# A change to a kernel

A Trainium2 kernel in raw Bass. Each change is traced through the code before it is run; then its result is given, and at the end why.

## The inputs

From the reference program:

~~~python
D_MODEL = 1024
BATCH = 1
SEQ = 512
DEPTH = 1
D_MIX = D_MODEL
C_CONV = D_MIX // 2
C_POOL = D_MIX - C_CONV
CONV_HEADS = 8
CONV_WIDTH = 31
POOL_WINDOWS = (2, 4, 8, 16)
N_POOL_GROUPS = len(POOL_WINDOWS)
POOL_GROUP = C_POOL // N_POOL_GROUPS
D_IN = 2 * C_CONV + C_POOL
D_FF = ((8 * D_MODEL // 3 + 255) // 256) * 256
RMS_EPS = 1e-6
LN_EPS = 1e-5
DEPTH_2 = 2
CHUNK = 64
Q_BLOCK = 128
N_A_LAYERS = DEPTH_2 // 2
N_B_LAYERS = DEPTH_2 - N_A_LAYERS
HEAD_DIM = 64
FOX_HEADS = D_MODEL // HEAD_DIM
DIFF_HEADS = D_MODEL // (2 * HEAD_DIM)
DIFF_V_DIM = 2 * HEAD_DIM
D_FF_2 = 2816
CONV_WIDTH_2 = 3
ROPE_THETA = 10000.0
RMS_EPS_2 = 1e-5
DN_ALPHA = (2 * DEPTH_2) ** 0.25
DN_BETA = (8 * DEPTH_2) ** -0.25
_drawn_inputs = setup_inputs
def setup_inputs(seed=0):
    out = dict(first_inputs(seed))
    for name, value in second_inputs(seed + 1).items():
        if name != "x":
            out[name + "_2"] = value
    return out
def setup_inputs(seed=0):
    import zlib
    import numpy as np
    out = dict(_drawn_inputs(seed))
    spreads = {}
    factors = {'b_in': 5.846, 'ln_b': 5.491, 'b_subln_g_2': 8.0, 'ffn_conv_b_2': 6.331}
    for name, (base, spread) in spreads.items():
        noise = np.random.default_rng([zlib.crc32(name.encode()), seed]).standard_normal(out[name].shape)
        drawn = base * np.exp(spread * noise) if base else spread * noise
        out[name] = __import__('jax').numpy.asarray(drawn.astype(out[name].dtype))
    for name, factor in factors.items():
        out[name] = (out[name] * factor).astype(out[name].dtype)
    return out
~~~

## The kernel

This version passes the check below. Parts that the changes do not touch are left out, as marked.

~~~python
from contextlib import ExitStack, contextmanager
import numpy as np
import concourse.bass as bass
from concourse import mybir
P = 128
S = 512
D = 1024
DT = D // P
QT = S // P
C_CONV = 512
CT = C_CONV // P
TAPS = 31
# ... lines 13 to 16 left out
HEAD = 64
FOX_HEADS = D // HEAD
CHUNK = 64
KEYS = S - P
# ... lines 21 to 24 left out
UNITS = DT
# ... lines 26 to 34 left out
AX_X = mybir.AxisListType.X
OPEN = 1
# ... lines 37 to 42 left out
STAGES = {}
# ... lines 44 to 48 left out
    STAGES[_name] = (_item, _turn)
# ... lines 50 to 85 left out
class Nth:
# ... lines 87 to 92 left out
    def times(self, m, k=0):
        return Nth(self.base * m + k, self.it, self.per * m)
    def n(self, k=0):
        return self.base + k if isinstance(self.it, int) else self.it * self.per + (self.base + k)
    def slot(self, size):
        assert self.per % size == 0
        return self.base % size
    def round(self, size, k=0):
        if isinstance(self.it, int):
            return self.base // size + k
        assert self.per % size == 0
        return self.it * (self.per // size) + (self.base // size + k)
class Chain:
    def __init__(self, eng, sem):
        self.eng, self.sem, self.count, self.it, self.per = eng, sem, 0, None, 0
    def did(self, ins):
        ins.then_inc(self.sem, 1)
        self.count += 1
    def sync(self, but=0):
        if self.it is None:
            self.eng.wait_ge(self.sem, self.count - but)
        else:
            self.eng.wait_ge(self.sem, self.it * self.per + self.count)
    def link(self, ins):
        self.did(ins)
        self.sync()
    @contextmanager
    def loop(self, times, per, first=0):
# ... lines 121 to 125 left out
        self.count, self.it = start + per * (times - first), None
def two_blocks(nc, A, out):
    ctx = ExitStack()
    with ctx:
        def sb(name, shape, dt=F32, stack=None):
            return (stack or ctx).enter_context(nc.sbuf_tensor(name, shape, dt))
        def pb(name, dt=F32):
            return ctx.enter_context(nc.psum_tensor(name, [P, 512], dt))
        def sem(name):
            return ctx.enter_context(nc.semaphore(name))
# ... lines 136 to 149 left out
        identr = sb("identr", [P, P], F32R)
        ident = identr.bitcast(F32)
        masks = sb("masks", [P, 2, P], F32R)
        work = sb("work", [P, 6, S])
        small = sb("small", [P, 108])
# ... lines 155 to 186 left out
        hid = sb("hid", [P, 2, S], stack=ffn)
        ffn.close()
        att = ExitStack()
        VH = sb("VH", [P, 2, S], F32R, stack=att)
        VL = sb("VL", [P, 2, S], F32R, stack=att)
        PTH = sb("PTH", [P, 2, QT * KEYS + S - P], F32R, stack=att)
        PTL = sb("PTL", [P, 2, QT * KEYS + S - P], F32R, stack=att)
        OH = sb("OH", [P, DT, S], F32R, stack=att)
        OL = sb("OL", [P, DT, S], F32R, stack=att)
        pmap = sb("pmap", [P, 4, S], stack=att)
        fox = ExitStack()
        wf, wf_h, wf_l = (x.rearrange("p (k h) -> p k h", h=FOX_HEADS)
                          for x in (pmap[:, 0, 0:DT * FOX_HEADS], PTH[:, 0, 0:DT * FOX_HEADS], PTL[:, 0, 0:DT * FOX_HEADS]))
        QX = sb("QX", [P, 2, 2, S], F32R, stack=fox)
        QB = sb("QB", [P, 2, 2, S], F32R, stack=fox)
        KX = sb("KX", [P, 2, S], F32R, stack=fox)
# ... lines 203 to 211 stand in the diff
        att.close()
        vt = work[:, 0, :]
        rot_sin = work[:, 1, :]
        qk = work[:, 2, :]
# ... lines 216 to 221 stand in the diff
        g_row, b_row = (last_rows[:, 2 * i:2 * i + 2, :].rearrange("p a s -> p (a s)") for i in range(2))
        shift_rows = [last_rows[:, 4 + i, :] for i in range(4)]
        x_last = work[:, 4, :]
        lam_row = [small[0:1, 40:42], small[0:1, 42:44], small[0:1, 44:45]]
        bank = [pb("bank0"), pb("bank1")]
        sc = [pb("score0"), pb("score1")]
# ... lines 228 to 230 left out
        wide_rstd, wide_mean = [sc[0], tb[0]], [sc[1], tb[1]]
        halves_of = [bank, ob]
        banks = bank + ob + sc
        y_bank = [sc[1], tb[1], tb[1], ob[0], ob[0], sc[1], sc[1], bank[0]]
# ... lines 235 to 245 left out
        bank_read = sems("bank_read", 2)
# ... lines 247 to 250 left out
        dv = sem("dv")
# ... lines 252 to 281 left out
        h_lo = sems("h_lo", 2)
        g_act = sem("g_act")
        ff_lin = sems("ff_lin", 2)
        gate_done = sem("gate_done")
        gate_a, gate_b = sem("gate_a"), sem("gate_b")
# ... lines 287 to 293 stand in the diff
        v_hi = sem("v_hi")
        qk_hi = sem("qk_hi")
        qk_lo = sem("qk_lo")
        s_done = sems("s_done", 2)
# ... lines 298 to 339 left out
        def rows_of_map(m):
            return [slice(HEAD * h + 32 * m, HEAD * h + 32 * m + 32) for h in range(2)]
# ... lines 342 to 345 left out
        def first_unit(u):
            return isinstance(u.it, int) and u.base == 0
# ... lines 348 to 353 left out
        def weave_units(Fori, part, apart=0):
            part(Nth(0), None)
            part(Nth(1), Nth(0))
            with Fori(0, (UNITS - 2) // 2 - apart) as it:
                for j in range(2):
                    part(Nth(2 + j, it, 2), Nth(1 + j, it, 2))
            for u in range(UNITS - 2 * apart, UNITS):
                part(Nth(u), Nth(u - 1))
            part(None, Nth(UNITS - 1))
        block = ctx.enter_context(nc.Block())
        @block.sync
        def _(sp):
# ... lines 366 to 387 left out
            for name, (r, n) in ROWS0.items():
                if name == "g_mix":
                    continue
                src = A[name]
                if len(src.shape) == 1:
                    src = src.rearrange("(t p) -> t p", p=P)
                else:
                    src = src.rearrange("l (t p) -> (l t) p", p=P)
# ... lines 396 to 437 left out
            def pack_k(u):
                turn = STAGES["qkv1"][1] + 4 * u + 1
                sp.wait_ge(bank_read[1], turn // 2 + 1)
                for e in range(2):
                    r = slice(HEAD * e, HEAD * e + HEAD)
                    sp.dma_start(KX[0:HEAD, e, :].bitcast(F32), part_l[1][r, :].bitcast(F32)).then_inc(k_packed[e], 16)
                    sp.dma_start(KX[HEAD:P, e, :].bitcast(F32), part_h[1][r, :].bitcast(F32)).then_inc(k_packed[e], 16)
                    sp.dma_start(KB[0:HEAD, e, :].bitcast(F32), part_h[1][r, :].bitcast(F32)).then_inc(k_packed[e], 16)
            def pack_bias(u):
                if u == 0:
                    sp.wait_ge(cc_ready, 2)
                else:
                    for c in range(2):
                        sp.wait_ge(s_done[c], 4 * u)
                for e in range(2):
                    for lo in range(2):
                        h = 32 * lo + 2 * u + e
                        sp.dma_start(KB[HEAD + lo:HEAD + lo + 1, e, :].bitcast(F32), CC[h:h + 1, :].bitcast(F32)).then_inc(k_packed[e], 16)
            def fox_load(u, j):
                g = Nth(STAGES["qkv1"][0] + 4 * u + j)
                c = j if j < 2 else 2
                src = a_in[:, :, c * D + u * P:c * D + (u + 1) * P]
# ... lines 460 to 463 left out
            def load_gates():
                sp.wait_ge(item_done, STAGES["qkv1"][0])
                sp.dma_start(wf[:, :, :], a_in[:, :, 3 * D:3 * D + FOX_HEADS]).then_inc(wf_in, 16)
                sp.dma_start(small[0:FOX_HEADS, 48:49], A["a_b_f_2"].rearrange("o h -> h o")).then_inc(wf_in, 16)
            for n in range(4 * UNITS + 8):
# ... lines 469 to 483 left out
                elif n >= 4 * UNITS:
                    c = n - 4 * UNITS
# ... lines 486 to 488 left out
            def halves_in(g, lower, upper):
                sp.wait_ge(w_lo, g.times(2).n(2 * (1 - RAW)))
                sp.dma_start(raw[:, g.slot(RAW), :, 0:HEAD], lower).then_inc(first_map[g.slot(RAW)], 16)
                sp.dma_start(raw[:, g.slot(RAW), :, HEAD:P], upper).then_inc(w_landed[g.slot(RAW)], 16)
            def diff_load(u, j):
                g = Nth(STAGES["qkv2"][0] + 4 * u + j)
                if j < 2:
                    w = (b_q, kv_w[:, :, 0:D])[j]
                    halves_in(g, w[:, :, u * HEAD:(u + 1) * HEAD], w[:, :, D // 2 + u * HEAD:D // 2 + (u + 1) * HEAD])
                else:
                    load(g, kv_w[:, 4 * (j - 2):4 * (j - 1), D + u * P:D + (u + 1) * P], 4)
# ... lines 500 to 514 stand in the diff
                for b in range(4):
                    r = 0 if b >= 2 else 32
                    sp.dma_start(rope[32 * b:32 * b + 32, 1, :], A["rope"][1][r:r + 32, :]).then_inc(rope_in, 16)
                sp.dma_start(lamr[:, :], A["b_lambda_2"].rearrange("o a d -> o (a d)")).then_inc(rope_in, 16)
            for n in range(4 * UNITS + 8):
# ... lines 520 to 522 left out
                if n < 4 * UNITS:
                    diff_load(*divmod(n, 4))
                else:
                    c = n - 4 * UNITS
                    g, w = Nth(STAGES["out2"][0] + c), b_out[:, :, c * P:(c + 1) * P]
                    load(g, w)
                if 0 <= u < UNITS and j == 0:
# ... lines 530 to 532 left out
            sp.wait_ge(item_done, STAGES["down2"][0])
            sp.dma_start(g_row, A["ln_ffn_g_2"][1:2, :].broadcast_to([P, D])).then_inc(rows_wide, 16)
            sp.dma_start(b_row, A["ln_ffn_b_2"][1:2, :].broadcast_to([P, D])).then_inc(rows_wide, 16)
            ov = out[0].rearrange("(q p) d -> p q d", p=P)
            for i, n in enumerate(Y_ORDER):
                q, half = divmod(n, 2)
                sp.wait_ge(y_done, i + 1)
                sp.dma_start(ov[:, q, half * S:(half + 1) * S], yout[:, n, :]).then_inc(y_out, 16)
            sp.wait_ge(y_out, 16 * 2 * QT)
        @block.gpsimd
        def _(pool):
            own = Chain(pool, gv)
            def low(g, kt=DT, turned=False, of=range(2), count=1):
                s = g.slot(SLOTS)
                for half in of:
# ... lines 548 to 552 left out
                    pool.wait_ge(w_hi, g.times(2).n(half + 1) if len(of) == 2 else count)
                    pool.tensor_tensor(wl, x, wh, ALU.subtract).then_inc(w_lo, 1)
# ... lines 555 to 566 left out
            pool.memset(masks[:, :, :].bitcast(F32), 0.0).then_inc(consts, 1)
# ... lines 568 to 571 left out
            pool.memset(masks[0:CHUNK, 1, CHUNK:P].bitcast(F32), MASKED).then_inc(consts, 1)
# ... lines 573 to 580 left out
            def lows_of_halves(m, follower):
                for h in range(2):
                    c = slice(h * HALF, (h + 1) * HALF)
                    for t, n in TILES_OF_HALF:
                        src = pairs_of[(DT * h + t) // 2 % 3][:, t % 2:t % 2 + n, :] if m == 1 else xres[:, t:t + n, c]
# ... lines 586 to 598 left out
            def pooled(i):
# ... lines 600 to 602 left out
                src, d, side = ppad[:, i, :], 1, 0
                while d < w:
                    dst = psums[:, side, :]
                    own.link(pool.tensor_tensor(dst[:, PAD:], src[:, PAD:], src[:, PAD - d:PAD + S - d], ALU.add))
                    src, d, side = dst, 2 * d, 1 - side
# ... lines 608 to 610 left out
            for n in range(12):
# ... lines 612 to 625 left out
                if n == 9:
                    pool.wait_ge(u_hi, 1)
                    pool.tensor_tensor(u_l[:, :], upad[:, PE_TILE, :], u_h[:, :].bitcast(F32), ALU.subtract).then_inc(u_lo, 1)
            def mixed_low(i):
                pool.wait_ge(pool_hi, i + 1)
                pool.tensor_tensor(XL[:, CT + i, :], mixp[:, i % 2, :], XH[:, CT + i, :].bitcast(F32),
                                   ALU.subtract).then_inc(pool_lo, 1)
# ... lines 633 to 638 left out
            for c in range(CT):
                pool.wait_ge(cv_hi, c + 1)
                pool.tensor_tensor(XL[:, c, :], vconv[:, c, :], XH[:, c, :].bitcast(F32),
                                   ALU.subtract).then_inc(cv_lo, 1)
# ... lines 643 to 652 left out
            def lows_of_hidden(name, layer):
                with pool.Fori(0, FT // 2) as it:
                    for j in range(2):
# ... lines 656 to 660 left out
                        pool.tensor_tensor(HL[:, bass.ds(it * 2 + j, 1), :], hid[:, j:j + 1, :],
                                           HH[:, bass.ds(it * 2 + j, 1), :].bitcast(F32), ALU.subtract).then_inc(h_lo[j], 1)
# ... lines 663 to 670 left out
            pool.tensor_tensor(wf_l[:, :, :], wf[:, :, :], wf_h[:, :, :].bitcast(F32), ALU.subtract).then_inc(wf_split, 1)
# ... lines 672 to 674 left out
            with pool.Fori(1, UNITS) as it:
# ... lines 676 to 679 left out
            lows_of_halves(3, "gu1")
            lows_of_hidden("gu1", 1)
            lows_of_down("down1")
            lows_of_halves(4, "qkv2")
            def sub_low(u):
# ... lines 685 to 709 stand in the diff
                    low(Nth(STAGES["out2"][0] + 2))
                else:
                    next_low(iu, 0)
                if not first_unit(au):
                    sub_low(au + -1)
                if iu is None:
# ... lines 716 to 726 stand in the diff
            for i in range(4, DT + 2):
                low(Nth(STAGES["out2"][0] + i))
            lows_of_halves(5, "gu2")
            lows_of_hidden("gu2", 2)
            lows_of_down("down2", True)
        @block.tensor
        def _(pe):
# ... lines 734 to 750 left out
            def bank_free(u):
                pe.wait_ge(bank_read[u.slot(2)], u.round(2))
# ... lines 753 to 1005 left out
            def mixer_ready(k):
                n = NORMS.index("conv")
                if k == CT + 2:
                    pe.wait_ge(rstd_ready, stat(n))
                    widen(sc[0], rstd, range(QT)).then_inc(rstd_wide, 1)
                    pe.wait_ge(shift_ready, centred_stat(n))
                    widen(sc[1], mean, range(QT)).then_inc(mean_wide, 1)
# ... lines 1013 to 1025 left out
            def unit_steps(name, u):
                turn0 = STAGES[name][1]
                item0 = STAGES[name][0]
                for tile in range(3):
                    for k in range(DT):
# ... lines 1031 to 1035 left out
                        step(u.times(4, item0 + part), tile % 2, XH, XL, k - kk, kk, UNIT[part],
                             part < 3, part != 2, tile < 2 and name == "qkv2")
# ... lines 1038 to 1045 left out
            def turn_v(name, u):
                pe.wait_ge(bank_read[0], u.times(4, STAGES[name][1] + 2).round(2, 1))
                bank_free(u.times(4, STAGES[name][1] + 3))
                for q in range(QT):
                    mm = pe.transpose(bank[1][:, q * P:(q + 1) * P], vt[:, q * P:(q + 1) * P], ident[:, :])
                mm.then_inc(v_turned, 1)
            def score(n, used, slot, i):
# ... lines 1053 to 1062 stand in the diff
                pe.wait_ge(ex[c], used.n() + OPEN)
                pe.matmul(sc[c][:, k], QX[:, slot, e, q], KX[:, e, k], start=True, stop=False)
                pe.matmul(sc[c][:, k], QB[0:HEAD + 2, slot, e, q], KB[0:HEAD + 2, e, k], start=False, stop=False)
                pe.matmul(sc[c][:, q], identr[:, :], masks[:, 0, :], start=False, stop=True).then_inc(s_done[c], 1)
            def turn_map(b, used, src, i):
                pe.wait_ge(pn[b], used.n(1))
                pe.wait_ge(pt_l[b], used.n() + OPEN)
                for j in range(i + 1):
                    mm = pe.transpose(tb[b][:, j * P:(j + 1) * P], src[:, j * P:(j + 1) * P], ident[:, :])
                mm.then_inc(t_done[b], 1)
            def attend(e, slot, turn):
                pe.wait_ge(o_read[e], turn.n() + OPEN)
                for j in range(QT):
                    mm = product(ob[e][:, j * P:], VH[:, slot, j * P:(j + 1) * P], VL[:, slot, j * P:(j + 1) * P],
                                 *(x[:, e, j * (KEYS + P):j * KEYS + S] for x in (PTH, PTL)), j == 0, j == QT - 1)
# ... lines 1078 to 1091 left out
            def out_steps(name, ready, pairs, scored):
                g, u = STAGES[name]
                for j, k in pairs:
# ... lines 1095 to 1097 left out
                    if k == 0 and j >= 2:
                        pe.wait_ge(ex[j - 2], scored + OPEN)
                    step(Nth(g + j), j if j < 2 else 2 + j, OH, OL, 0, k, DT, True, True)
                    yield
            def fox_slot(u):
                slot = u.slot(2)
                def work_of(sl):
# ... lines 1105 to 1115 left out
                    if sl >= 10:
                        e = sl - 10
                        pe.wait_ge(pt_l[e], u.times(4, 4).n() + OPEN)
                        pe.wait_ge(bank_read[1], u.times(4, STAGES["qkv1"][1] + 3).round(2, 1))
                        attend(e, slot, u)
                return work_of
            def fox_part(iu, au):
                if au is None:
                    unit_steps_fed("qkv1", 2)
                elif iu is None:
                    def ready(k):
                        for e in range(2):
                            pe.wait_ge(o_read[e], k + 1 + OPEN)
# ... lines 1129 to 1142 left out
            def diff_slot(u):
                slot = u.slot(2)
                first = 4 * UNITS
                def work_of(sl):
                    if sl == 1 and first_unit(u):
                        pe.wait_ge(lam_a, 1)
                        pe.matmul(tb[0][:, 0:1], ones[0:1, :], lam_row[2], start=True, stop=True).then_inc(lam_b, 1)
                    if sl == 3 and first_unit(u):
                        pe.wait_ge(lam_d, 1)
                    if sl == 1 and not first_unit(u):
                        turn_v("qkv2", u)
                    if sl == 2 and not (isinstance(u.it, int) and u.base == 0):
                        mean_square(u + -1)
# ... lines 1156 to 1162 stand in the diff
                        turn_map(i % 2, u.times(2, first + i // 2), pmap[:, 2 * (i % 2), :], i)
                    if sl == 11:
                        for b in range(2):
                            pe.wait_ge(pt_l[b], u.times(2, first + 2).n() + OPEN)
                        pe.wait_ge(bank_read[1], u.times(4, STAGES["qkv2"][1] + 3).round(2, 1))
                        attend(0, slot, u + UNITS)
# ... lines 1169 to 1174 left out
            def diff_part(iu, au):
                if au is None:
                    unit_steps_fed("qkv2", 4)
                elif iu is None:
                    def ready(k):
                        pe.wait_ge(sub_lo, k + 1 + OPEN)
# ... lines 1181 to 1185 left out
                    weave(unit_steps("qkv2", iu), diff_slot(au), FIRST_DIFF_STEPS, DT, lambda: turn_v("qkv2", au))
                else:
                    weave(unit_steps("qkv2", iu), diff_slot(au), DIFF_STEPS)
# ... lines 1189 to 1193 left out
        def _(act):
            own = Chain(act, av)
            def high(g, kt=DT, turned=False, of=range(2)):
                s = g.slot(SLOTS)
                act.wait_ge(w_landed[g.slot(RAW)], g.round(RAW, 1) * 16)
                if not (isinstance(g.it, int) and g.base < SLOTS):
                    act.wait_ge(item_done, g.n(1 - SLOTS))
                for half in of:
# ... lines 1202 to 1205 left out
                    act.activation(wh, x, ACT.Copy).then_inc(w_hi, 1)
# ... lines 1207 to 1212 left out
            def norm_in_halves(m, follower=None, gain=None):
# ... lines 1214 to 1224 left out
                def scaled(h, p, tiles=range(2)):
# ... lines 1226 to 1228 left out
                    for t in (2 * p + j for j in tiles):
                        at_t = t + (DT if m > 4 else 0)
                        act.wait_ge(x_centred, centred_tile(m, h, t) + 1)
                        act.activation(xres[:, t, c], xres[:, t, c], ACT.Identity, bias=pcol(f"ln_{gain}_b_2", at_t),
                                       scale=pcol(f"ln_{gain}_g_2", at_t)).then_inc(xn_ready, 1)
# ... lines 1234 to 1237 left out
                def tops(h, p, tiles=range(2)):
# ... lines 1239 to 1241 left out
                    for t, w in TILES_OF_HALF:
# ... lines 1243 to 1245 left out
                        src = pairs_of[(DT * h + t) // 2 % 3][:, t % 2:t % 2 + w, :] if m == 1 else xres[:, t:t + w, c]
# ... lines 1247 to 1319 left out
            for n, (kind, c) in enumerate(IN_ORDER):
# ... lines 1321 to 1335 left out
                if 3 <= n < 7:
                    act.wait_ge(taps_split, 2)
                    for j in range((n - 3) * DIAG_CHUNK, min((n - 2) * DIAG_CHUNK, TAPS)):
                        act.activation(dg_h[:, j, :], ident[:, :], ACT.Copy,
                                       scale=tap_h[:, j:j + 1].bitcast(F32)).then_inc(diag_h, 1)
# ... lines 1341 to 1416 left out
            def value_out(name, iu):
                act.wait_ge(item_done, iu.times(4, STAGES[name][0] + 4).n())
                src = ob[1 if name == "qkv1" else 0] if first_unit(iu) else bank[0]
                act.activation(vt[:, :], src[:, :], ACT.Copy).then_inc(bank_read[0], 1)
            def unit_high(name, iu, j):
                turned = j >= 2 and name == "qkv2" and not last_unit(iu)
                if turned:
                    act.wait_ge(first_map[j - 2], iu.times(16, 16).n(16))
                high(iu.times(4, STAGES[name][0] + j + 2), (UNIT[2:] + UNIT[:2])[j], turned)
            SLOT_OF_ITEM = (4, 8, 10, 12)
            def fox_part(iu, au):
                for sl in range(13):
                    if au is not None:
# ... lines 1430 to 1436 left out
                        if sl >= 11:
# ... lines 1438 to 1442 left out
                            act.activation(OH[r, at(au), :], ob[e][r, :].rearrange("p (a s) -> p a s", a=1), ACT.Copy).then_inc(o_hi, 1)
                    if iu is None and sl in SLOT_OF_ITEM[:2]:
                        high(Nth(STAGES["out1"][0] + 2 + SLOT_OF_ITEM.index(sl)))
                    if iu is not None and sl in SLOT_OF_ITEM:
                        j = SLOT_OF_ITEM.index(sl)
                        if j < 2:
                            act.wait_ge(item_done, iu.times(4, STAGES["qkv1"][0] + j + 1).n())
                            if au is not None:
                                for packed, count in ((q_packed, 6),) if j == 0 else ((k_packed[0], 5), (k_packed[1], 5)):
                                    act.wait_ge(packed, iu.times(16 * count).n())
                            act.activation(part_h[j], bank[j][:, :], ACT.Copy,
                                           scale=1.0 if j else HEAD ** -0.5).then_inc(qk_hi, 1)
# ... lines 1455 to 1467 left out
            def conv_hidden(name, layer):
                warm(ACT.Silu)
                def hidden(it, j):
                    g = Nth(STAGES[name][0] + 2 * j, it, 4)
                    for side, dst in ((0, act_g), (1, hid)):
                        act.wait_ge(item_done, g.n(1 + side))
                        if side == 0:
                            act.wait_ge(hid_ready[j], Nth(FT * (layer - 1) + j, it, 2).round(2) + OPEN)
                        else:
                            act.wait_ge(h_lo[j], Nth(FT * layer + j, it, 2).round(2) + OPEN)
                        n = it * 2 + (j + FT * side)
                        act.activation(dst[:, j, :], ff_banks(it, j)[side][:, :], ACT.Identity, bias=ff_par(layer - 1, 3, n),
                                       scale=ff_par(layer - 1, 2, n)).then_inc(ff_lin[side], 1)
                        high(g + side + 3)
                    act.wait_ge(bank_read[0], Nth(STAGES[name][1] + 2 * j, it, 4).round(2, 1))
                    act.activation(act_g[:, j, :], act_g[:, j, :], ACT.Silu).then_inc(g_act, 1)
                    act.wait_ge(hid_ready[j], Nth(FT * (layer - 1) + j, it, 2).round(2, 1) + OPEN)
                    act.activation(HH[:, bass.ds(it * 2 + j, 1), :], hid[:, j:j + 1, :], ACT.Copy).then_inc(h_hi, 1)
# ... lines 1486 to 1493 left out
            norm_in_halves(4, "qkv2", "ffn")
            def sub_root(u):
                act.wait_ge(sub_var, u.n(1))
                act.activation(osq[:, :], ob[1][:, :], ACT.Ln, bias=small[:, 46:47], scale=1.0 / P).then_inc(sub_ln, 1)
                act.wait_ge(sub_ln, u.n(1))
                act.activation(osq[:, :], osq[:, :], ACT.Exp, scale=-0.5).then_inc(sub_rs, 1)
            def sub_high(u):
# ... lines 1501 to 1508 stand in the diff
                if au is None:
# ... lines 1510 to 1520 stand in the diff
                    if sl == 2:
                        value_hi(1, au)
                        if before is not None:
                            sub_root(before)
# ... lines 1525 to 1529 left out
                    if sl == 4 and before is not None:
                        sub_high(before)
                    if iu is None and sl in HIGH_AT[:2]:
                        high(Nth(STAGES["out2"][0] + 2 + HIGH_AT.index(sl)))
                    if iu is not None:
# ... lines 1535 to 1538 left out
                    if sl == 12:
# ... lines 1540 to 1542 left out
                        act.wait_ge(o_done[0], au.n(UNITS + 1))
                        act.wait_ge(sub_lo, au.n() + OPEN)
                        act.activation(osb[:, :], ob[0][:, :], ACT.Copy).then_inc(o_read[0], 1)
                        act.wait_ge(o_read[0], au.n(UNITS + 1) + OPEN)
# ... lines 1547 to 1560 left out
            for h in range(2):
# ... lines 1562 to 1568 left out
                act.activation(x_last[:, c], xres[:, DT - 1, c], ACT.Copy, scale=pcol("ln_ffn_g_2", 2 * DT - 1)).then_inc(x_scaled, 1)
                root(n, h)
        @block.vector
        def _(dve):
            own = Chain(dve, dv)
            def add_squares(x, count):
                own.link(dve.tensor_tensor(tmp[0], x, x, ALU.mult))
                dve.tensor_tensor(ssq, ssq, tmp[0], ALU.add).then_inc(*count)
# ... lines 1577 to 1588 left out
            def moments(n, width, eps, h=None):
# ... lines 1590 to 1593 left out
                count = stat(n, h or 0)
# ... lines 1595 to 1665 left out
            def counted(per):
                return lambda first, times: own.loop(times, per)
# ... lines 1668 to 1710 left out
            def taps(c, a, b):
                for j in range(a, b):
# ... lines 1713 to 1715 left out
                    if j == 0:
                        ins = dve.tensor_scalar(part, upad[:, c, 0:S], tap(0, c), pcol("b_dw", c), ALU.mult, ALU.add)
                    elif j == 1:
                        ins = dve.tensor_scalar(part, upad[:, c, 1:1 + S], tap(1, c), None, ALU.mult)
                    else:
                        ins = dve.scalar_tensor_tensor(out=vconv[:, c, :] if j == TAPS - 2 else part, in0=upad[:, c, j:j + S],
# ... lines 1722 to 1801 left out
            def residual(name, items_of_tile, factor, gain, in_place=False):
# ... lines 1803 to 1817 left out
                if name in ("out1", "out2"):
# ... lines 1819 to 1824 left out
                    def add_up(t):
# ... lines 1826 to 1830 left out
                        to = (ssum, ssq) if t == DT - 3 else (sum_banks[0][:, :], sum_banks[1][:, :])
# ... lines 1832 to 1896 left out
            def fox_part(iu, au):
                for sl in range(13):
                    if au is not None:
# ... lines 1900 to 1913 left out
                        if sl >= 11:
# ... lines 1915 to 1917 left out
                            dve.tensor_tensor(OL[r, at(au), :], ob[e][r, :].rearrange("p (a s) -> p a s", a=1),
                                              OH[r, at(au), :].bitcast(F32), ALU.subtract).then_inc(o_read[e], 1)
                    if iu is not None and sl in (4, 8):
                        j = sl // 4 - 1
                        dve.wait_ge(qk_hi, iu.times(2, j).n(1))
                        dve.scalar_tensor_tensor(out=part_l[j], in0=bank[j][:, :], scalar=1.0 if j else HEAD ** -0.5,
                                                 in1=part_h[j].bitcast(F32), op0=ALU.mult,
                                                 op1=ALU.subtract).then_inc(bank_read[j], 1)
# ... lines 1926 to 1929 left out
            def conv_hidden(name, layer):
                def hidden(it, j):
                    h = Nth(FT * (layer - 1) + j, it, 2)
                    for side, dst in ((0, act_g), (1, hid)):
                        n = it * 2 + (j + FT * side)
                        src = ff_banks(it, j)[side]
# ... lines 1936 to 1939 left out
                        dve.scalar_tensor_tensor(
                            out=dst[:, j, 2:], in0=src[:, 0:S - 2], scalar=ff_par(layer - 1, 0, n),
                            in1=dst[:, j, 2:], op0=ALU.mult, op1=ALU.add).then_inc(bank_read[side], 1)
                    dve.wait_ge(bank_read[1], Nth(STAGES[name][1] + 2 * j + 1, it, 4).round(2, 1))
# ... lines 1944 to 1953 left out
            def make_lambda():
                for k in range(2):
                    own.link(dve.tensor_tensor(lamr[:, 2 * k * HEAD:(2 * k + 1) * HEAD], lamr[:, 2 * k * HEAD:(2 * k + 1) * HEAD],
                                               lamr[:, (2 * k + 1) * HEAD:(2 * k + 2) * HEAD], ALU.mult))
                    ins = dve.tensor_reduce(lam_row[0][:, k:k + 1], lamr[:, 2 * k * HEAD:(2 * k + 1) * HEAD], AX_X, ALU.add)
                    if k == 0:
                        own.link(ins)
                    else:
                        ins.then_inc(lam_c, 1)
                dve.wait_ge(lam_c, 2)
                own.link(dve.tensor_tensor(lam_row[2], lam_row[1][:, 0:1], lam_row[1][:, 1:2], ALU.subtract))
                dve.tensor_scalar(lam_row[2], lam_row[2], LAMBDA_INIT, None, ALU.add).then_inc(lam_a, 1)
                dve.wait_ge(lam_b, 1)
                dve.tensor_copy(small[:, 49:50], tb[0][:, 0:1]).then_inc(lam_d, 1)
                dve.wait_ge(lam_d, 1)
            def head_scaled(u):
                dve.wait_ge(sub_rs, u.n(1))
                dve.scalar_tensor_tensor(out=osb[:, :], in0=osb[:, :], scalar=small[:, 47:48], in1=osq[:, :],
# ... lines 1972 to 1991 stand in the diff
                    dve.wait_ge(ex[c], au.times(4, 4 * UNITS + i).n(1) + OPEN)
                    own.did(dve.reciprocal(small[:, 8 + m + c:9 + m + c], small[:, 4 + m + c:5 + m + c]))
                own.sync()
                own.link(dve.tensor_tensor(small[:, 9 + m:10 + m], small[:, 9 + m:10 + m], small[:, 49:50], ALU.mult))
                own.link(dve.tensor_scalar(pmap[:, m + 1, 0:k], pmap[:, m + 1, 0:k], small[:, 9 + m:10 + m], None, ALU.mult))
                dve.scalar_tensor_tensor(out=pmap[:, m, 0:k], in0=pmap[:, m, 0:k], scalar=small[:, 8 + m:9 + m],
                                         in1=pmap[:, m + 1, 0:k], op0=ALU.mult, op1=ALU.subtract).then_inc(pn[i % 2], 1)
            def diff_part(iu, au):
# ... lines 2000 to 2006 stand in the diff
                    if sl == 2:
                        value_lo(1, au)
                    if sl < 8:
                        row_max(sl, au.times(4, first + sl // 2))
                    if sl == 3 and not first_unit(au):
                        head_scaled(au + -1)
                    if iu is not None and sl in (5, 9):
                        rope_products(iu, (sl - 5) // 4)
                    if sl in (2, 4, 6, 8):
                        combine(au, sl // 2 - 1)
# ... lines 2017 to 2023 stand in the diff
            residual("out2", 1, ALPHA, "attn")
            conv_hidden("gu2", 2)
            residual("down2", len(DOWN), ALPHA, "ffn")
TAP_LOADS = 1 + 8
CONSTS = 3 + 2 * CT + 2 + PAD + 1 + 2
def rope_tables():
# ... lines 2030 to 2032 left out
    return np.stack([np.concatenate([cos, cos, cos, cos]), np.concatenate([-sin, sin, -sin, sin])])
# ... lines 2034 to 2049 left out
~~~

## The check

Each version is built for the chip and then run in the instruction-level simulator with its race detector on. The run must end, and the outputs must be finite and agree with the reference within bounds. A version can fail by a data race, a semaphore race, a deadlock, NaN or inf, wrong values, a read of memory that it has not written, or a refusal by the build. The simulator fills memory that was never written with NaN and refuses most reads of bytes that still belong to an earlier tile.

## Change 1, to the kernel above

~~~diff
--- before.py
+++ after.py
@@ -203,9 +203,10 @@
         KB = sb("KB", [P, 2, S], F32R, stack=fox)
         fox.close()
         dif = ExitStack()
-        QKH = sb("QKH", [P, 2, 2, S], F32R, stack=dif)
-        QKL = sb("QKL", [P, 2, 2, S], F32R, stack=dif)
-        QHZ, QLZ = (x[:, 1, 0:2 * S].rearrange("p (c s) -> p c s", c=2) for x in (PTH, PTL))
+        QD = sb("QD", [P, 2, 2, S], F32R, stack=dif)
+        QZ = sb("QZ", [P, 2, 2, S], F32R, stack=dif)
+        KD = PTH[:, 1, 0:2 * S].rearrange("p (c s) -> p c s", c=2)
+        QL = PTL[:, 1, 0:S]
         rope = sb("rope", [P, 2, S], stack=dif)
         lamr = sb("lamr", [1, 4 * HEAD], stack=dif)
         dif.close()
@@ -216,6 +217,7 @@
         osb = work[:, 3, :]
         osq = work[:, 4, :]
         CC = work[:, 5, :].bitcast(F32R)
+        rot_k = work[:, 5, :]
         gate_z, gate_e, gate_one = (pmap[0:FOX_HEADS, i, :] for i in (1, 2, 3))
         part_h = [work[:, 1 + j, :].bitcast(F32R) for j in range(2)]
         part_l = [work[:, 3 + j, :].bitcast(F32R) for j in range(2)]
@@ -287,7 +289,8 @@
         bias_ones = sem("bias_ones")
         q_packed, k_packed = sem("q_packed"), sems("k_packed", 2)
         hid_ready = sems("hid_ready", 2)
-        roped = sem("roped")
+        roped, bank_roped = sem("roped"), sem("bank_roped")
+        q_top, k_top, k_low = sem("q_top"), sem("k_top"), sem("k_low")
         zeros_ready, q_padded = sem("zeros_ready"), sem("q_padded")
         cc_ready = sem("cc_ready")
         v_turned = sem("v_turned")
@@ -500,15 +503,17 @@
             def pad_q(u):
                 if u == 0:
                     sp.wait_ge(zeros_ready, 2)
-                else:
-                    for c in range(2):
-                        sp.wait_ge(s_done[c], 4 * (UNITS + u))
-                slot, lo_count = u % 2, 2 * u + 1
-                for z, x, ready, count in ((QHZ, QKH, qk_hi, 2 * UNITS + lo_count), (QLZ, QKL, qk_lo, lo_count + OPEN)):
-                    sp.wait_ge(ready, count)
-                    for c in range(2):
-                        for r in rows_of_map(c):
-                            sp.dma_start(z[r, c, :].bitcast(F32), x[r, slot, 0, :].bitcast(F32)).then_inc(q_padded, 16)
+                slot = u % 2
+                own_rows, other_rows = [rows_of_map(c) for c in range(2)], [rows_of_map(1 - c) for c in range(2)]
+                sp.wait_ge(q_top, 2 * u + 2)
+                for r, o in zip(own_rows[1], other_rows[1]):
+                    sp.dma_start(QD[o, slot, 1, :].bitcast(F32), QD[r, slot, 1, :].bitcast(F32)).then_inc(q_padded, 16)
+                sp.wait_ge(qk_lo, u + 1 + OPEN)
+                for r, o in zip(own_rows[0], other_rows[0]):
+                    sp.dma_start(QD[o, slot, 0, :].bitcast(F32), QD[r, slot, 0, :].bitcast(F32)).then_inc(q_padded, 16)
+                for c in range(2):
+                    for r in own_rows[c]:
+                        sp.dma_start(QZ[r, slot, c, :].bitcast(F32), QL[r, :].bitcast(F32)).then_inc(q_padded, 16)
             def load_rope():
                 sp.wait_ge(item_done, STAGES["qkv2"][0])
                 sp.dma_start(rope[:, 0, :], A["rope"][0]).then_inc(rope_in, 16)
@@ -685,25 +690,21 @@
                 pool.wait_ge(sub_hi, u.n(1))
                 pool.tensor_tensor(OL[:, at(u), :], osb[:, :].rearrange("p (a s) -> p a s", a=1),
                                    OH[:, at(u), :].bitcast(F32), ALU.subtract).then_inc(sub_lo, 1)
-            for x in (QHZ, QLZ):
-                pool.memset(x.bitcast(F32), 0.0).then_inc(zeros_ready, 1)
-            def rope_sum(iu, j):
-                pool.wait_ge(bank_read[j], iu.times(4, STAGES["qkv2"][1] + j).round(2, 1))
+            def rope_sum(iu):
+                pool.wait_ge(bank_read[0], iu.times(4, STAGES["qkv2"][1]).round(2, 1))
                 pool.tensor_tensor(qk[:, :], qk[:, :], rot_sin[:, :], ALU.add).then_inc(roped, 1)
-            def rope_low(iu, j):
-                pool.wait_ge(qk_hi, iu.times(2, 2 * UNITS + j).n(1))
-                pool.tensor_tensor(QKL[:, iu.slot(2), j, :], qk[:, :], QKH[:, iu.slot(2), j, :].bitcast(F32),
-                                   ALU.subtract).then_inc(qk_lo, 1)
+            def rope_low(iu):
+                pool.wait_ge(q_top, iu.times(2).n(1))
+                pool.wait_ge(q_padded, iu.times(128).n())
+                pool.tensor_tensor(QL[:, :], qk[:, :], QD[:, iu.slot(2), 0, :].bitcast(F32), ALU.subtract).then_inc(qk_lo, 1)
             def next_low(iu, j):
                 low(iu.times(4, STAGES["qkv2"][0] + j + 2), (UNIT[2:] + UNIT[:2])[j], j >= 2 and not last_unit(iu))
             def unit_lows(iu, au):
                 if au is None:
                     next_low(iu, 1)
-                    rope_sum(iu, 0)
                     next_low(iu, 2)
-                    rope_low(iu, 0)
-                    rope_sum(iu, 1)
-                    rope_low(iu, 1)
+                    for slot in range(2):
+                        pool.memset(QZ[:, slot].bitcast(F32), 0.0).then_inc(zeros_ready, 1)
                     next_low(iu, 3)
                     return
                 if iu is None:
@@ -716,11 +717,9 @@
                     low(Nth(STAGES["out2"][0] + 3))
                 else:
                     next_low(iu, 1)
-                    rope_sum(iu, 0)
-                    rope_low(iu, 0)
+                    rope_sum(iu)
+                    rope_low(iu)
                     next_low(iu, 2)
-                    rope_sum(iu, 1)
-                    rope_low(iu, 1)
                     next_low(iu, 3)
             weave_units(pool.Fori, unit_lows, 1)
             sub_low(Nth(UNITS - 1))
@@ -1053,10 +1052,10 @@
                 c = n % 2
                 q, k = slice(i * P, (i + 1) * P), slice(0, (i + 1) * P)
                 pe.wait_ge(ex[c], used.n() + OPEN)
-                pe.matmul(sc[c][:, k], QLZ[:, c, q], QKH[:, slot, 1, k], start=True, stop=False)
-                pe.matmul(sc[c][:, k], QHZ[:, c, q], QKH[:, slot, 1, k], start=False, stop=False)
-                pe.matmul(sc[c][:, k], QHZ[:, c, q], QKL[:, slot, 1, k], start=False, stop=False)
-                pe.matmul(sc[c][:, q], identr[:, :], masks[:, 1, :], start=False, stop=True).then_inc(s_done[c], 1)
+                pe.matmul(sc[c][:, k], QD[:, slot, c, q], KD[:, c, k], start=True, stop=False)
+                pe.matmul(sc[c][0:CHUNK, i * P + CHUNK:(i + 1) * P], identr[0:CHUNK, 0:CHUNK], masks[0:CHUNK, 1, CHUNK:P],
+                          start=False, stop=False)
+                pe.matmul(sc[c][:, k], QZ[:, slot, c, q], KD[:, c, k], start=False, stop=True).then_inc(s_done[c], 1)
             def score_packed(n, used, slot, i):
                 c, e = n % 2, n % 2
                 q, k = slice(i * P, (i + 1) * P), slice(0, (i + 1) * P)
@@ -1156,7 +1155,9 @@
                     if sl < 8:
                         if sl == 0:
                             pe.wait_ge(q_padded, u.times(128).n(128))
-                            pe.wait_ge(qk_lo, u.times(2, 2).n() + OPEN)
+                            pe.wait_ge(k_low, u.n(1))
+                        if sl == 1:
+                            pe.wait_ge(bank_read[1], u.times(4, STAGES["qkv2"][1] + 1).round(2, 1))
                         score(sl, u.times(4, first + sl // 2), slot, sl // 2)
                     if sl in (4, 6, 8, 10):
                         i = sl // 2 - 2
@@ -1501,8 +1502,16 @@
                 act.wait_ge(sub_n, u.n(1))
                 act.activation(OH[:, at(u), :], osb[:, :].rearrange("p (a s) -> p a s", a=1), ACT.Copy).then_inc(sub_hi, 1)
             def rope_hi(iu, j):
-                act.wait_ge(roped, iu.times(2, j + 1).n())
-                act.activation(QKH[:, iu.slot(2), j, :], qk[:, :], ACT.Copy).then_inc(qk_hi, 1)
+                if j == 0 and first_unit(iu):
+                    act.wait_ge(bank_roped, 1)
+                elif j == 0:
+                    act.wait_ge(roped, iu.n())
+                else:
+                    act.wait_ge(bank_roped, iu.n(2))
+                src = bank[j] if j or first_unit(iu) else qk
+                for c in range(2):
+                    to = KD[:, c, :] if j else QD[:, iu.slot(2), c, :]
+                    act.activation(to, src[:, :], ACT.Copy).then_inc(k_top if j else q_top, 1)
             HIGH_AT = (3, 5, 8)
             def diff_part(iu, au):
                 first = 4 * UNITS
@@ -1510,11 +1519,11 @@
                     unit_high("qkv2", iu, 1)
                     unit_high("qkv2", iu, 2)
                     rope_hi(iu, 0)
+                    rope_hi(iu, 1)
+                    unit_high("qkv2", iu, 3)
+                    value_out("qkv2", iu)
                     act.wait_ge(lam_c, 1)
                     act.activation(lam_row[1], lam_row[0], ACT.Exp).then_inc(lam_c, 1)
-                    value_out("qkv2", iu)
-                    rope_hi(iu, 1)
-                    unit_high("qkv2", iu, 3)
                     return
                 before = None if first_unit(au) else au + -1
                 for sl in range(13):
@@ -1972,20 +1981,44 @@
                                          op0=ALU.mult, op1=ALU.mult).then_inc(sub_n, 1)
             def rope_products(iu, j):
                 scale = 1.0 if j else HEAD ** -0.5
+                in_bank = j == 1 or first_unit(iu)
                 dve.wait_ge(item_done, iu.times(4, STAGES["qkv2"][0] + j + 1).n())
-                dve.wait_ge(qk_lo, iu.times(2, j).n() + OPEN)
-                own.did(dve.scalar_tensor_tensor(out=qk[:, :], in0=bank[j][:, :], scalar=scale, in1=rope[:, 0, :],
-                                                 op0=ALU.mult, op1=ALU.mult))
+                if not in_bank:
+                    dve.wait_ge(qk_lo, iu.n() + OPEN)
+                    own.did(dve.scalar_tensor_tensor(out=qk[:, :], in0=bank[j][:, :], scalar=scale, in1=rope[:, 0, :],
+                                                     op0=ALU.mult, op1=ALU.mult))
+                rot = rot_k if in_bank else rot_sin
                 for h in range(2):
                     of, to = slice(HEAD * h, HEAD * h + HEAD), slice(HEAD - HEAD * h, P - HEAD * h)
-                    if h:
+                    if h and not in_bank:
                         own.sync()
-                    ins = dve.scalar_tensor_tensor(out=rot_sin[to, :], in0=bank[j][of, :], scalar=scale, in1=rope[of, 1, :],
+                    ins = dve.scalar_tensor_tensor(out=rot[to, :], in0=bank[j][of, :], scalar=scale, in1=rope[of, 1, :],
                                                    op0=ALU.mult, op1=ALU.mult)
-                    if h:
+                    if h and not in_bank:
                         ins.then_inc(bank_read[j], 1)
                     else:
                         own.did(ins)
+                if in_bank:
+                    own.sync()
+                    own.link(dve.scalar_tensor_tensor(out=bank[j][:, :], in0=bank[j][:, :], scalar=scale, in1=rope[:, 0, :],
+                                                      op0=ALU.mult, op1=ALU.mult))
+                    dve.tensor_tensor(bank[j][:, :], bank[j][:, :], rot[:, :], ALU.add).then_inc(bank_roped, 1)
+            def first_q_low(iu):
+                dve.wait_ge(q_top, 1)
+                dve.tensor_tensor(QL[:, :], bank[0][:, :], QD[:, 0, 0, :].bitcast(F32), ALU.subtract).then_inc(qk_lo, 1)
+                dve.wait_ge(q_top, 2)
+                dve.wait_ge(qk_lo, 1 + OPEN)
+                own.did(dve.memset(small[:, 89:90], 0.0).then_inc(bank_read[0], 1))
+            def k_lows(iu):
+                for c in range(2):
+                    dve.wait_ge(k_top, iu.times(2, c + 1).n())
+                    for i, (r, o) in enumerate(zip(rows_of_map(c), rows_of_map(1 - c))):
+                        ins = dve.tensor_tensor(KD[o, c, :], bank[1][r, :], KD[r, c, :].bitcast(F32), ALU.subtract)
+                        if i == 0:
+                            own.did(ins)
+                        else:
+                            own.sync()
+                            ins.then_inc(bank_read[1] if c else k_low, 1)
             def combine(au, i):
                 k, m = (i + 1) * P, 2 * (i % 2)
                 for c in range(2):
@@ -2000,7 +2033,9 @@
                 first = 4 * UNITS
                 if au is None:
                     rope_products(iu, 0)
+                    first_q_low(iu)
                     rope_products(iu, 1)
+                    k_lows(iu)
                     make_lambda()
                     return
                 for sl in range(11):
@@ -2017,7 +2052,9 @@
                     if sl in (4, 7, 8, 10):
                         i = (4, 7, 8, 10).index(sl)
                         map_lo(i % 2, au.times(2, first + i // 2), 0, i)
-            weave_units(counted(40), diff_part)
+                if iu is not None:
+                    k_lows(iu)
+            weave_units(counted(46), diff_part)
             head_scaled(Nth(UNITS - 1))
             dve.wait_ge(sub_n, UNITS)
             dve.wait_ge(sub_lo, UNITS + OPEN)
~~~

### Trace

1. Hunks, in order.
 - Buffers: QKH/QKL become QD/QZ at equal size, slotted by unit. KD is PTH[:,1,0:1024] and QL is PTL[:,1,0:512], the bytes of the old QHZ/QLZ. rot_k is work[:,5], the old CC.
 - Semaphores: bank_roped, q_top, k_top and k_low are added.
 - SP `pad_q`: copies inside QD and from QL to QZ; the s_done wait is dropped.
 - Pool: only q is summed and lowered; the QZ memsets move into the first part.
 - PE: three score matmuls (QD×KD, mask on a 64×64 corner, QZ×KD), with new waits at sl 0 and sl 1.
 - Act: `rope_hi` writes QD or KD twice; the lambda Exp moves later.
 - DVE: in-bank rope, `first_q_low`, `k_lows`, and 40 becomes 46.

2. Is the algebra right? Map 0 owns rows 0-31 and 64-95. QD[:,c] holds q_hi on its own rows and the same q_hi on the other rows. KD[:,c] holds k_hi on its own rows and k_lo on the others. The first matmul gives hi·hi + hi·lo. QZ is q_lo on own rows and zero elsewhere, giving lo·hi. The mask writes rows 0-63, columns 64-127 of the diagonal tile, which is where `masks[0:CHUNK, 1, CHUNK:P]` is nonzero. The first matmul clears bits and covers all of k, so the later two add. Values agree.

3. q_padded: 2+2+4 copies × 16 = 128 per unit. PE waits 128(u+1), and pool waits 128u before rewriting QL. Both match.

4. QD and QZ reuse at u=2. Act waits `roped` ≥ 2, which follows bank_read[0] from DVE, which follows item_done for unit 2's q. PE scored unit 0 a whole part earlier, and matmuls complete in program order. The dropped s_done wait is covered by this chain. DMA over QD[o,slot,0] waits qk_lo ≥ u+1+OPEN, after the pool's read of it.

5. Can DVE overwrite qk while Act's second q copy reads it? `rope_low` waits only q_top 2u+1. The next q product stands at sl 5 after `row_max(0, au)`, whose s_done follows q_padded, which follows q_top ≥ 2u+2. That chain closes it.

6. KD is single buffered. `rope_products(iu, 1)` is at sl 9, after row_max of slots 6 and 7, so all eight scores of au are done before bank_roped and Act's KD writes. Safe. bank_roped counts: unit 0 gives 1 and 2, unit u gives u+2, as `iu.n(2)` asks.

7. qk_lo has two producers, DVE for unit 0 and pool from unit 1. Pool's first waits q_padded ≥ 128, and SP had waited 1+OPEN before that. DVE's own wait precedes its bank_read[0] for unit 1. No wait can be met by the wrong producer.

8. The chain count: combine 4×4=16, q rope 2, k rope 3, k_lows 2, total 23 per part and 46 per trip. It agrees.

9. Prologue order: DVE rope q, Act two q_top, DVE low, rope k, Act two k_top, k_lows, make_lambda; Act's Exp comes after value_out, whose items need highs issued earlier. No cycle is printed. QZ memsets follow `lows_of_halves(4)` and two qkv2 lows, after the FFN readers; SP waits zeros_ready 2.

10. Operands: each DVE tensor_tensor has one PSUM input, and PSUM outputs are fp32. `first_q_low` puts two increments on one memset; the Trainium skill does not say whether that is limited. The other users of work[:,5] at this stage are in lines left out.

11. Publication of the k lows. The text is `ins = dve.tensor_tensor(KD[o, c, :], ...)`, then for i=1 `own.sync()` and only afterwards `ins.then_inc(bank_read[1] if c else k_low, 1)`. For c=0: ins0 writes rows 32-63 and increments dv; ins1 writes rows 96-127 and is already issued; then DVE waits for ins0; the k_low increment belongs to ins1. So the DVE wait sits behind the instruction that signals. Does k_low then say anything about ins0? In `rope_products` the sync stands before the h=1 instruction, where no data dependence needs it. Here it stands behind the instruction that signals.

12. Who reads? PE at sl 0 does `pe.wait_ge(k_low, u.n(1))` and then `score(0)`, which reads `KD[:, c, k]` over all 128 partitions, rows 32-63 included. q_padded comes through SP from the q side and says nothing about ins0. At u=0, lam_a is waited only at sl 1. At u=3 turn_v is also at sl 1. So at u=3 only k_low can carry ins0's completion to score 0. VectorE's queue is strict FIFO at issue. The Trainium skill's VectorE page does give a hold for instructions changing start quadrant (output 32 then 96), which could order these on silicon; it is a model of the engine, not a semaphore edge a detector need follow.

13. The same shape on c=1: bank_read[1] is raised by ins1, while the DVE wait for ins0 (rows 0-31 of KD[:,1], reading bank[1] rows 32-63) comes only after it. `turn_v` passes bank_free on bank_read[1] and transposes into bank[1].

14. The sl 1 wait: `bank_read[1]` ≥ `u.times(4, turn0 + 1).round(2)`. `pack_k` shows a finished read of that turn is turn//2+1, so this is one short and is already met before k_lows. For u≥1, turn_v in the same slot waits turn0+3, round(2), which equals the right count. For u=0 turn_v is elsewhere, and lam_a follows DVE syncs covering both ins0s.

15. Weighing: arithmetic, counts, buffer reuse and start-up order hold. The weak place is the publication of KD's low rows, with a late sync and a short wait. Values would probably be right, since DVE runs in order, so the expected failure is the detector reporting PE's read of KD in score 0 of unit 0 against DVE's write of rows 32-63. If the detector accepts in-order VectorE completion, steps 11-14 all close and the version passes.

Verdict before the run: it fails with a data race (chance of passing: 35 in 100).

### Result

The version was refused by the build.

~~~text
AssertionError: I-11393: 2 semaphore updates (bank_read0, dv) on one instruction; bass accepts 1. The compiler would reject dv. Put dv on a later instruction.
  line 358, in weave_units: part(Nth(0), None)
  line 2036, in diff_part: first_q_low(iu)
  line 2011, in first_q_low: own.did(dve.memset(small[:, 89:90], 0.0).then_inc(bank_read[0], 1))
  line 109, in did: ins.then_inc(self.sem, 1)
~~~

## Trying a fix

Step 10 noted this: line 2011 gives its memset bank_read[0], and `did` at line 109 adds dv, where 1 update is accepted. The memset should keep bank_read[0], with a DVE wait replacing its dv edge. The `own.sync()` of step 11 is moved ahead of the second write beside it.

~~~diff
--- before.py
+++ after.py
@@ -2009,14 +2009,16 @@
                 dve.wait_ge(q_top, 2)
                 dve.wait_ge(qk_lo, 1 + OPEN)
-                own.did(dve.memset(small[:, 89:90], 0.0).then_inc(bank_read[0], 1))
+                dve.memset(rot_k[:, 0:1], 0.0).then_inc(bank_read[0], 1)
+                dve.wait_ge(bank_read[0], iu.times(4, STAGES["qkv2"][1]).round(2, 1))
             def k_lows(iu):
                 for c in range(2):
                     dve.wait_ge(k_top, iu.times(2, c + 1).n())
                     for i, (r, o) in enumerate(zip(rows_of_map(c), rows_of_map(1 - c))):
+                        if i:
+                            own.sync()
                         ins = dve.tensor_tensor(KD[o, c, :], bank[1][r, :], KD[r, c, :].bitcast(F32), ALU.subtract)
                         if i == 0:
                             own.did(ins)
                         else:
-                            own.sync()
                             ins.then_inc(bank_read[1] if c else k_low, 1)
             def combine(au, i):
~~~

The memset carries one update and writes a `rot_k` cell already read and later rewritten. DVE's wait orders its increment before bank_roped 2 and `value_out`. Dropping one prologue dv count leaves the 46 per trip intact. The moved sync now stands before the instruction that raises k_low or bank_read[1]; the wait at sl 1 already asks for `round(2, 1)`. Left-out users of the banks and a pipeline never yet run could still hide a race or deadlock, so passing is only somewhat likely. Chance of passing: 62 in 100.

The patched version failed with a data race.

~~~text
PsumBankConflict: PSUM bank conflict (core 0): DVE READ(bank0) and the earlier Activation READ(bank0) both use PSUM bank 0, partitions 0-31, and nothing orders them: the earlier instruction is Activation instruction #935 and engine DVE is only synchronized with Activation instructions through #934. Two engines may not access one 2048-byte PSUM bank within the same 32-partition quadrant at the same time, reads included and whether or not their bytes overlap (here partitions 0-127 on Activation and 0-127 on DVE): the bank is one single-ported RAM per partition and the hardware does not arbitrate. On trn2 the NEFF runs to completion and NRT reports TRAINIUM_NC_ERROR_TYPE_PSUM_COLLISION (NRT_EXEC_COMPLETED_WITH_ERR, code 1004), a colliding read can return corrupted data and a colliding Activation or DVE write is mostly dropped; measured for every pairing of a PE write, an Activation read or write and a DVE read or write in one block, clean across quadrants and across banks. Order the two with a semaphore wait, or put them on different banks. (neuron-cc's scheduler fences such pairs, in a
~~~

### A second try, on top of the first

The double update is gone; the first fault was rightly named and hid this one. The message, cut at its end, sets a DVE read of bank0 against Activation read #935, with DVE synchronized only through #934. In the prologue `rope_hi` copies `bank[0]` into QD twice, each copy raising q_top. `first_q_low` waits `q_top` for 1, then reads `bank[0]` while the second copy may still read it; its wait for 2 comes only afterwards. Shared reads of one PSUM bank collide too. The change set this off by copying from the bank twice. The wait for 2 must precede the subtraction. `k_lows` has the same slip on `bank[1]`: at c 0 it waits for one `k_top` of the unit, so it must wait for both.

~~~diff
--- before.py
+++ after.py
@@ -2005,7 +2005,6 @@
                     dve.tensor_tensor(bank[j][:, :], bank[j][:, :], rot[:, :], ALU.add).then_inc(bank_roped, 1)
             def first_q_low(iu):
-                dve.wait_ge(q_top, 1)
+                dve.wait_ge(q_top, 2)
                 dve.tensor_tensor(QL[:, :], bank[0][:, :], QD[:, 0, 0, :].bitcast(F32), ALU.subtract).then_inc(qk_lo, 1)
-                dve.wait_ge(q_top, 2)
                 dve.wait_ge(qk_lo, 1 + OPEN)
                 dve.memset(rot_k[:, 0:1], 0.0).then_inc(bank_read[0], 1)
@@ -2013,5 +2012,5 @@
             def k_lows(iu):
                 for c in range(2):
-                    dve.wait_ge(k_top, iu.times(2, c + 1).n())
+                    dve.wait_ge(k_top, iu.times(2, 2).n())
                     for i, (r, o) in enumerate(zip(rows_of_map(c), rows_of_map(1 - c))):
                         if i:
~~~

Both Activation copies now end before DVE reads either bank again. Activation waits for nothing from DVE between its two copies, so no cycle arises, and the dv counts stay as they were. At c 1 the wait is already met. The remaining risk is another unordered pair later in the pipeline, such as the bank[1] reuse by `turn_v` or a left-out reader; the printed waits appear to cover these, so passing is more likely than not. Chance of passing: 71 in 100.

The patched version passed the check.

The run confirms that the bank 0 collision is gone; the patched version was not run on a chip. The two patches together cure both faults: the memset carries one update, and `first_q_low` and `k_lows` read their bank only after both Activation copies. It gives up the overlap of DVE's first low with the second copy, for the first q and every k. No run tested alone the `k_lows` wait, the moved `own.sync()`, the memset's new cell or DVE's added wait.

## Why change 1 failed

The rule of one semaphore update per instruction comes from the build's message. Before the change every printed site chose one increment: `rope_products` had either `ins.then_inc(bank_read[j], 1)` or `own.did(ins)`. The refusal came while tracing `part(Nth(0), None)`, so the race check had not yet run.

The second fault was behind it. The Trainium skill's PSUM page says that two engines may not access one bank in the same quadrant at once, two reads included. Before the change Act copied the rotated values from `qk`, in SBUF, so Act and DVE did not share a bank at this place. The change rotates q of the first unit and every k inside the bank. Act copies each twice from there, and one count of `q_top` or `k_top` orders only the first copy before the subtraction.

On a chip. The build refuses this version, so no program exists and nothing reaches a chip.

The trace in hindsight. Step 10 went wrong on the refusal. It saw "two increments on one memset" and then left the point open, and step 15 did not weigh it. The printed code keeps the two apart: `rope_products` has `ins.then_inc(bank_read[j], 1)` or else `own.did(ins)`, and `k_lows` splits likewise. That is a warning, and the message states the limit. Step 10 also checked the PSUM inputs within one instruction and did not ask which other engine reads the same bank meanwhile.

The verdict was right that the version fails. The data race it named was not what stopped the build, and the race that the next run reported was another one: two reads of bank 0, by Activation and DVE.

Steps 11 to 13 and 15 rested the forecast on the late `own.sync()`. The first try moved it before the race check had ever run. The last sentence of step 15 is false: with the point of steps 11 to 14 closed, the build would still refuse the double update, and the reads of bank 0 would still collide behind it.

Step 14 misread the change. The new line ends in `.round(2, 1)`, which is turn // 2 + 1 and so the full count; the wait is not one short, and it covers the last low write of map 1. The "short wait" of step 15 repeats this error. The patched version keeps it as it was.

To carry over. When a change passes a compute instruction to a helper that calls `then_inc`, count the semaphore updates already on that instruction; a second one is refused by this build. If nearby code always chooses between the helper and a direct increment, treat a line that does both as a likely refusal. When a copy's source moves from SBUF into a PSUM bank, order every other engine's access to the same 32-partition quadrants of that bank, reads included, against all the copies and not just the first.
